# A change to a kernel

A Trainium2 kernel in raw Bass. Each change is traced through the code before it is run; then its result is given, and at the end why.

## The inputs

From the reference program:

~~~python
D_MODEL = 1024
BATCH = 1
SEQ = 1024
DEPTH = 1
SSD_EXPAND = 2
SSD_D_INNER = SSD_EXPAND * D_MODEL
SSD_HEAD_DIM = 64
SSD_N_HEADS = SSD_D_INNER // SSD_HEAD_DIM
SSD_N_GROUPS = 4
SSD_HEADS_PER_GROUP = SSD_N_HEADS // SSD_N_GROUPS
SSD_D_STATE = 128
SSD_CONV_WIDTH = 4
SSD_CHUNK = 128
SSD_CONV_DIM = SSD_D_INNER + 2 * SSD_N_GROUPS * SSD_D_STATE
ATTN_HEAD_DIM = 64
ATTN_N_HEADS = D_MODEL // ATTN_HEAD_DIM
ATTN_N_KV_HEADS = 4
ATTN_REP = ATTN_N_HEADS // ATTN_N_KV_HEADS
ATTN_WINDOW = 128
ATTN_WIDTH = ATTN_N_HEADS * ATTN_HEAD_DIM
KV_WIDTH = ATTN_N_KV_HEADS * ATTN_HEAD_DIM
ROPE_THETA = 10000.0
FFN_D_FF = 2816
FFN_CONV_WIDTH = 3
NORM_EPS = 1e-6
IN_SIZES = (SSD_D_INNER, SSD_CONV_DIM, SSD_N_HEADS, ATTN_WIDTH, KV_WIDTH, KV_WIDTH, D_MODEL, D_MODEL)
IN_PROJ_DIM = sum(IN_SIZES)
kernel_name = "hybrid_ssd_swa_sink_gated_convffn"
~~~

The reference program's inputs, by name, type and shape:

~~~text
x: float32 [1, 1024, 1024]
positions: int32 [1, 1024]
norm_mix_pre_w: float32 [1, 1024]
w_in: float32 [1, 1024, 8736]
ssd_conv_w: float32 [1, 4, 3072]
ssd_conv_b: float32 [1, 3072]
ssd_dt_bias: float32 [1, 32]
ssd_a_log: float32 [1, 32]
ssd_d: float32 [1, 32]
ssd_norm_w: float32 [1, 2048]
ssd_w_out: float32 [1, 2048, 1024]
attn_sinks: float32 [1, 16]
attn_w_out: float32 [1, 1024, 1024]
w_mix_out: float32 [1, 1024, 1024]
norm_mix_post_w: float32 [1, 1024]
norm_ffn_pre_w: float32 [1, 1024]
ffn_w_up: float32 [1, 1024, 5632]
ffn_conv_w: float32 [1, 3, 5632]
ffn_conv_b: float32 [1, 5632]
ffn_w_down: float32 [1, 2816, 1024]
norm_ffn_post_w: float32 [1, 1024]
~~~

## The kernel

This version passes the check below. Parts that the changes do not touch are left out, as marked.

~~~python
from contextlib import ExitStack
import concourse.bass as bass
from concourse import mybir
P = 128
SEQ = 1024
D = 1024
KT = D // P
NT = SEQ // P
HALF = 512
INNER = 2048
NH = 32
NG = 4
HPG = NH // NG
HD = 64
GW = HPG * HD
# ... lines 16 to 18 left out
REP = AH // NG
ROWS = NH + D + 2 * NG * HD
# ... lines 21 to 23 left out
K0 = Q0 + D
V0 = K0 + NG * HD
FF = 2816
FT = FF // P
EPS = 1e-6
# ... lines 29 to 34 stand in the diff
I32 = mybir.dt.int32
ALU = mybir.AluOpType
# ... lines 37 to 49 left out
def hybrid_block_kernel(nc, A, out):
    def scratch(name, shape):
        return nc.dram_tensor(name, shape, F32, kind="Internal").ap()
# ... lines 53 to 56 left out
    gate_s = scratch("gate_s", (2 * KT, P, SEQ))
    o_s = scratch("o_s", (KT, P, SEQ))
    y_s = scratch("y_s", (2 * KT, P, SEQ))
    x2_s = scratch("x2_s", (NT, P, D))
    ff_s = scratch("ff_s", (FT, P, SEQ))
    with ExitStack() as whole:
        def hold(ctx, name, shape, dt=F32):
            return ctx.enter_context(nc.sbuf_tensor(name, shape, dt))
        ident = hold(whole, "ident", [P, P])
        consts_done = whole.enter_context(nc.semaphore("consts_done"))
        with ExitStack() as early:
            utri = hold(early, "utri", [P, P])
            band = hold(early, "band", [P, 3, P])
            ones = hold(early, "ones", [P, P])
            u_hi = hold(early, "u_hi", [P, KT, SEQ], F32R)
            u_lo = hold(early, "u_lo", [P, KT, SEQ], F32R)
            dt_v = hold(early, "dt_v", [P, NT, NH])
            acs = hold(early, "acs", [P, NT, NH])
            ea = hold(early, "ea", [P, NT, NH])
            decay = hold(early, "decay", [P, NT, NH])
            cdecay = hold(early, "cdecay", [P, NT, NH])
            cos_t = hold(early, "cos_t", [P, NT, HD // 2])
            sin_t = hold(early, "sin_t", [P, NT, HD // 2])
            carry = Carry(nc, early)
            front(nc, A, rows_s, acs_s, feat_s, tok_s, ident, utri, band, ones, consts_done, u_hi, u_lo,
# ... lines 82 to 88 stand in the diff
    def __enter__(self):
        self.ctx.__enter__()
# ... lines 91 to 95 left out
    def sb(self, name, shape, dt=F32):
        return self.ctx.enter_context(self.nc.sbuf_tensor(f"{self.tag}_{name}", shape, dt))
    def ps(self, name, shape):
        return self.ctx.enter_context(self.nc.psum_tensor(f"{self.tag}_{name}", shape, F32))
    def sem(self, name):
        self.used.append(self.nc.alloc_semaphore(name=f"{self.tag}_{name}"))
        return self.used[-1]
    def sems(self, name, n):
        return [self.sem(f"{name}{i}") for i in range(n)]
# ... lines 105 to 107 left out
    def __init__(self, eng, sem, base=0):
        self.eng, self.sem, self.n, self.base = eng, sem, 0, base
# ... lines 110 to 115 left out
def matmul3(pe, dst, s_hi, s_lo, m_hi, m_lo, first, last):
    pe.matmul(dst, s_hi, m_hi, start=first, stop=False)
    pe.matmul(dst, s_hi, m_lo, start=False, stop=False)
    return pe.matmul(dst, s_lo, m_hi, start=False, stop=last)
def bcast(ap, n):
    return ap.unsqueeze(2).to_broadcast([ap.shape[0], ap.shape[1], n])
# ... lines 122 to 128 left out
class Carry:
    def __init__(self, nc, ctx):
# ... lines 131 to 142 stand in the diff
            return self.used[-1]
        self.z_in = [sem(f"z_in{i}") for i in range(2)]
        self.g_in = [sem(f"g_in{i}") for i in range(2)]
# ... lines 146 to 152 stand in the diff
          dt_v, acs, ea, decay, cdecay, cos_t, sin_t, carry):
    TAPS = 4
# ... lines 155 to 157 left out
    with Stage(nc, "fr") as s:
# ... lines 159 to 162 left out
        w_row = s.sb("w_row", [P, D])
# ... lines 164 to 166 left out
        w_raw, w_hi, w_lo = carry.g_raw, carry.g_hi, carry.g_lo
        ps_a = s.ps("ps_a", [P, SEQ])
        ps = (ps_a[:], carry.ps[:].rearrange("p a n -> p (a n)"))
# ... lines 170 to 174 left out
        raw = s.sb("raw", [P, NT, NH])
# ... lines 176 to 204 left out
        w_in, f_stored, t_stored = s.sems("w_in", 2), s.sems("f_stored", 2), s.sems("t_stored", 2)
# ... lines 206 to 576 left out
        def _(pe):
# ... lines 578 to 659 left out
            for k in range(KT):
                pe.wait_ge(carry.z_lo_done, k + 1)
                last = matmul3(pe, carry.ps[:, 0], u_hi[:, k, 0:P], u_lo[:, k, 0:P], carry.z_hi[:, k], carry.z_lo[:, k],
                               k == 0, k == KT - 1)
            last.then_inc(carry.z_done, 1)
            pe.wait_ge(carry.g_lo_done, 1)
# ... lines 666 to 668 left out
def mixers(nc, A, rows_s, acs_s, feat_s, tok_s, gate_s, o_s, y_s, ident, utri, band, u_hi, u_lo,
           dt_v, acs, ea, decay, cdecay, cos_t, sin_t, carry):
    R2 = HD // 2
    with Stage(nc, "mx") as s:
        z_hi, z_lo, g_raw, g_hi, g_lo = carry.z_hi, carry.z_lo, carry.g_raw, carry.g_hi, carry.g_lo
        g_out = s.sb("g_out", [P, 2, HALF])
        x_in = s.sb("x_in", [P, 2, GW])
# ... lines 676 to 682 left out
        xdt = s.sb("xdt", [P, GW])
# ... lines 684 to 693 stand in the diff
        d_row = s.sb("d_row", [P, NH])
# ... lines 695 to 719 left out
        z_in, g_in, z_hi_done, z_lo_done = carry.z_in, carry.g_in, carry.z_hi_done, carry.z_lo_done
        g_hi_done, g_lo_done, z_done = carry.g_hi_done, carry.g_lo_done, carry.z_done
        rows_in, norm_in, step_in = s.sem("rows_in"), s.sem("norm_in"), s.sems("step_in", 2)
        z_exp_done, z_used, gate_done, gate_out = (s.sem(n) for n in "z_exp_done z_used gate_done gate_out".split())
        g_stored, y_stored, o_stored = s.sems("g_stored", 2), s.sems("y_stored", 2), s.sems("o_stored", 2)
# ... lines 725 to 731 left out
            s.sem(n) for n in "rotated qk_turned q_ready scored masked max_ready exp_done sink_done p_turned p_ready pv_done o_ready o_turned o_out".split())
# ... lines 733 to 738 stand in the diff
        def _(sp):
            def load_step(g, c):
                j = c % 2
                for dst, src in (
# ... lines 743 to 748 left out
                    (x_in[:, j], tok_s[c, :, bass.ds(g * GW, GW)]),
                    (b_tok[:, j], tok_s[c, :, bass.ds(INNER + g * P, P)]),
                    (bc_f[:, j], feat_s.rearrange("(b g) p n -> g p b n", b=2)[g, :, :, c * P:(c + 1) * P]),
                ):
                    sp.dma_start(dst, src).then_inc(step_in[j], 16)
            def load_z(g, q):
                if q >= 2:
                    sp.wait_ge(z_lo_pool, 4 * g + (2 * q - 6))
                sp.dma_start(carry.z_raw(q), A["w_z"][g, :, 2 * q:2 * q + 2]).then_inc(z_in[q % 2], 16)
            def group(g, first, last):
                if not first:
# ... lines 760 to 769 stand in the diff
                            load_z(g + 1, q)
# ... lines 771 to 781 left out
            for dst, src in ((d_row, "d_row"), (sinks, "sink_row")):
                sp.dma_start(dst[:], A[src].partition_broadcast(P)).then_inc(rows_in, 16)
# ... lines 784 to 789 left out
        def _(pool):
            def group(g, first, last):
# ... lines 792 to 815 left out
                for c in range(NT):
# ... lines 817 to 842 left out
                    elif not last:
                        for k in range(4):
                            pool.wait_ge(z_hi_done, KT * g + (KT + k + 1))
# ... lines 846 to 859 stand in the diff
                if not opening:
                    act.wait_ge(y_stored[j], before)
                act.activation(y_t[:, j], ps_e[:].rearrange("p (a n) -> p a n", a=4), ACT.Copy).then_inc(y_out, 1)
                act.wait_ge(o_turned, n + 1)
                if not opening:
                    act.wait_ge(o_stored[j], before)
                act.activation(o_t[:, j], ps_f[:, 0:2 * P].rearrange("p (a n) -> p a n", a=2), ACT.Copy).then_inc(o_out, 1)
                act.wait_ge(y_out, n + 1)
                act.dma_start(y_s[bass.ds(4 * g, 4), :, c * P:(c + 1) * P].rearrange("a p n -> p a n"),
                              y_t[:, j]).then_inc(y_stored[j], 16)
                act.wait_ge(o_out, n + 1)
                act.dma_start(o_s[bass.ds(2 * g, 2), :, c * P:(c + 1) * P].rearrange("a p n -> p a n"),
                              o_t[:, j]).then_inc(o_stored[j], 16)
            def split_z(g, k):
                q = k // 2
                act.wait_ge(z_in[q % 2], 16 * (2 * g + q // 2 + 1))
                act.activation(z_hi[:, k], carry.z_raw(q)[:, k % 2], ACT.Copy).then_inc(z_hi_done, 1)
            def split_gate(w, use):
                act.wait_ge(g_in[w], 16 * (use + 1))
                act.activation(g_hi[:, w], g_raw[:, w], ACT.Copy).then_inc(g_hi_done, 1)
            def group(g, first, last):
                for c in range(NT):
                    j, n = c % 2, NT * g + c
                    opening = first and c == 0
                    act.wait_ge(z_done, n + 1)
# ... lines 885 to 892 left out
                    act.activation(q_t[:], ps_a[:, 0:2 * P].rearrange("p (a n) -> p a n", a=2), ACT.Copy)
                    act.activation(k_t[:, j], ps_a[:, 2 * P:3 * P], ACT.Copy).then_inc(q_ready, 1)
                    if opening:
# ... lines 896 to 904 stand in the diff
                    if not opening:
# ... lines 906 to 911 stand in the diff
                        ins = act.activation(sc[:, r, 0:keys], sc[:, r, 0:keys], ACT.Exp, bias=negm[:, r:r + 1],
# ... lines 913 to 918 left out
                    act.activation(g_out[:, j], ps_g[:], ACT.Copy).then_inc(gate_out, 1)
                    act.wait_ge(gate_out, n + 1)
                    act.dma_start(gate_s[4 * g + c // 2, :, j * HALF:(j + 1) * HALF], g_out[:, j]).then_inc(g_stored[j], 16)
# ... lines 922 to 928 left out
                    act.activation(p_t[:, :, 0:b], ps_s[:].rearrange("p a b (k n) -> p (a b) k n", n=P)[:, :, 0:b],
                                   ACT.Copy).then_inc(p_ready, 1)
# ... lines 931 to 937 left out
            group(0, True, False)
# ... lines 939 to 944 stand in the diff
                    act.wait_ge(sems[j], 16 * NG * NT // 2)
        @block.vector
        def _(dve):
            def split_z(g, k):
                dve.wait_ge(z_hi_done, KT * g + k + 1)
                dve.tensor_tensor(z_lo[:, k], carry.z_raw(k // 2)[:, k % 2], z_hi[:, k].bitcast(F32), ALU.subtract).then_inc(z_lo_done, 1)
            def split_gate(w, u):
                dve.wait_ge(g_hi_done, u + 1)
                dve.tensor_tensor(g_lo[:, w], g_raw[:, w], g_hi[:, w].bitcast(F32), ALU.subtract).then_inc(g_lo_done, 1)
# ... lines 954 to 961 left out
            def group(g, first, last):
# ... lines 963 to 967 left out
                for c in range(NT):
# ... lines 969 to 976 left out
                    dve.wait_ge(cb_done, n + 1)
# ... lines 978 to 985 stand in the diff
                    if not opening:
# ... lines 987 to 1000 left out
                    dve.tensor_tensor(mx[:, 1], sink, mx[:, 0], ALU.subtract).then_inc(max_ready, 1)
                    dve.wait_ge(z_sig_done, n + 1)
                    dve.tensor_tensor(silu[:], ps_z[:], silu[:], ALU.mult).then_inc(z_used, 1)
# ... lines 1004 to 1046 left out
        def _(pe):
            def gate(g, c, ks, opening):
                j, w = c % 2, (c // 2) % 2
                if ks[0] == 0:
                    pe.wait_ge(g_lo_done, 4 * g + c // 2 + 1)
                    if not opening:
                        pe.wait_ge(gate_out, NT * g + c)
# ... lines 1054 to 1058 left out
            def z(g, c, ks, opening):
                if ks[0] == 0 and not opening:
                    pe.wait_ge(z_used, NT * g + c)
# ... lines 1062 to 1068 left out
                if ks[-1] == KT - 1:
                    last.then_inc(z_done, 1)
            def next_z(g, c, last, ks):
                if c < NT - 1:
# ... lines 1073 to 1078 stand in the diff
                for r in range(REP):
                    for b in range(blocks):
# ... lines 1081 to 1100 left out
            def group(g, first, last_group):
                for c in range(NT):
# ... lines 1103 to 1125 left out
                    for r in range(REP):
                        lo = (r % 2) * HD
# ... lines 1128 to 1149 left out
                    for r in range(REP):
                        for b in range(keys // P):
                            last = pe.transpose(ps_s[:, r // 2, r % 2, b * P:(b + 1) * P], sc[:, r, b * P:(b + 1) * P], ident[:])
                    last.then_inc(p_turned, 1)
                    next_z(g, c, last_group, range(3, KT))
            group(0, True, False)
# ... lines 1156 to 1164 stand in the diff
    PB = 2 * NBK
    PAIRS = KT // 2
# ... lines 1167 to 1184 stand in the diff
        pre = at("pre", 160, [P, D])
        merged = at("merged", 164, [P, KT, SEQ])
        x_t = merged[:, 0:2]
# ... lines 1188 to 1192 left out
        v, r0, tmp, r = (at(n, 205.5 + i / 16, [P, 2, TH]) for i, n in enumerate(("v", "r0", "tmp", "r")))
# ... lines 1194 to 1230 left out
        ps = s.ps("ps", [P, 3, D])
        ps_t = s.ps("ps_t", [P, KT, P])
        ps_f = ps_t[:].rearrange("p (j t) n -> p j t n", j=2)
        bank = [ps[:, n // 2, (n % 2) * HALF:(n % 2 + 1) * HALF] for n in range(6)]
        ps_p1, ps_p6, ps_p2, ps_p4, ps_p3, ps_p5 = bank
        ps_p7 = ps_t[:, 0:KT // 2].rearrange("p k n -> p (k n)")
        up_a, up_b = ps[:, 1], ps[:, 2]
        junk = ps[:, 1, 0:HALF]
        s_in, sig_in = s.sems("s_in", 3), s.sems("sig_in", 2)
        s_hi_done, s_lo_done, sig_done, merge_done, scaled, out_done, o_free = (
            s.sem(n) for n in "s_hi_done s_lo_done sig_done merge_done scaled out_done o_free".split())
        rows_in, m_in, x_in, stored = s.sem("rows_in"), s.sems("m_in", 3), s.sems("x_in", 2), s.sems("stored", 2)
        c_hi_done, c_lo_done, m_hi_done, m_lo_done, mix_done, sq_done, v_ready, r0_ready = (
# ... lines 1244 to 1249 stand in the diff
        first_hi_done, first_lo_done, op_hi_done, op_lo_done, t_ready = (
            s.sem(n) for n in "first_hi_done first_lo_done op_hi_done op_lo_done t_ready".split())
# ... lines 1252 to 1256 left out
        first_in, raw_in = s.sems("first_in", 2), s.sems("raw_in", 2)
        f_in, g_in = s.sems("f_in", 6), s.sems("g_in", 7)
        dw_in, dw_hi_done, dw_lo_done = s.sems("dw_in", 2), s.sem("dw_hi_done"), s.sem("dw_lo_done")
# ... lines 1260 to 1266 left out
        x_tiles = A["x"].rearrange("(t p) d -> t p d", p=P)
        out_tiles = out.rearrange("(t p) d -> t p d", p=P)
        N_OPS, N_PRODUCTS, N_SUMS = 7, 7, 4
# ... lines 1270 to 1277 stand in the diff
        a11 = h_hi[:, LO, 0:HALF], h_lo[:, LO, 0:HALF]
        a12 = h_hi[:, HI, 0:HALF], h_lo[:, HI, 0:HALF]
        a22 = h_hi[:, HI, HALF:SEQ], h_lo[:, HI, HALF:SEQ]
        s3 = h_hi[:, LO, HALF:SEQ], h_lo[:, LO, HALF:SEQ]
# ... lines 1282 to 1285 left out
        def raw(odd):
# ... lines 1287 to 1310 left out
        FIRST = ((0, e_f[:], 0), (4, h_f[:, 1, LO, 0:HALF], 1), (8, s2_f[:], 2), (12, h_f[:, 1, LO, HALF:SEQ], 3),
# ... lines 1312 to 1330 left out
        def ps_d(q, j):
            return ps[:, 2 if q % 2 else 0, j * HALF:(j + 1) * HALF]
# ... lines 1333 to 1338 left out
        def row_tile(ap):
            return ap.rearrange("p (a b c) -> p a b c", a=2, b=4)
# ... lines 1341 to 1348 stand in the diff
                    sp.wait_ge(out_done, n - 1)
# ... lines 1350 to 1356 stand in the diff
            def load_x(t):
                if t >= 2:
# ... lines 1359 to 1361 left out
            def load_pair(i, odd):
                for dst, f in zip(raw(odd), (2 * i, 2 * i + 1)):
                    sp.dma_start(dst, A["w_up"][f]).then_inc(raw_in[odd], 16)
# ... lines 1365 to 1368 left out
            def store_ff(i):
                sp.wait_ge(ff_done, i + 1)
                sp.dma_start(ff_s[bass.ds(i, 1)].rearrange("a p n -> p (a n)"), fo[:]).then_inc(ff_stored, 16)
            def load_down(m):
# ... lines 1373 to 1377 left out
                    sp.wait_ge(t_ready, N_SUMS * LAST)
                else:
# ... lines 1380 to 1395 stand in the diff
                load_x(t)
            sp.wait_ge(out_done, MERGE)
            sp.dma_start(post[:], A["mix_post_row"].partition_broadcast(P)).then_inc(rows_in, 16)
            sp.dma_start(pre[:], A["ffn_pre_row"].partition_broadcast(P)).then_inc(rows_in, 16)
            sp.dma_start(cw[:], A["ffn_conv"]).then_inc(cw_in, 16)
# ... lines 1401 to 1427 left out
        def _(pool):
            def sums(t):
# ... lines 1430 to 1432 left out
                pool.tensor_tensor(h0[:, LO, c], s1_f[:, :, c], h0[:, LO, c], ALU.subtract).then_inc(s2_ready, 1)
                pool.wait_ge(s2_ready, t - TH + 1)
                pool.tensor_tensor(h0[:, HI, c], h0[:, HI, c], h0[:, LO, c], ALU.subtract).then_inc(s4_ready, 1)
            def weight_sums(i, odd):
                raw_b, raw_a = raw(odd)
                pool.wait_ge(raw_in[odd], raw_count(i, odd))
                pool.tensor_tensor(t_f[:, 0], raw_b[:, LO], raw_a[:, LO], ALU.subtract).then_inc(t_ready, 1)
                pool.wait_ge(t_ready, N_SUMS * i - (N_SUMS - 1))
                pool.tensor_tensor(t_f[:, 1], raw_b[:, HI], t_f[:, 0], ALU.subtract).then_inc(t_ready, 1)
            def more_weight_sums(i, odd):
                raw_b, raw_a = raw(odd)
# ... lines 1444 to 1453 stand in the diff
                if t > TH:
                    sums(t - 1)
# ... lines 1456 to 1468 left out
            for g in (0, 1, 2, 3, 5, 4):
                k, place, n = FIRST[g]
# ... lines 1471 to 1475 left out
                pool.dma_start(place, ff_s[k:k + place.shape[1], :, 0:HALF].rearrange("k p n -> p k n")).then_inc(f_in[g], 16)
# ... lines 1477 to 1490 left out
        def _(act):
# ... lines 1492 to 1553 left out
            def split_ff(h, k):
                if k == LAST:
                    act.wait_ge(ff_done, FT)
                else:
                    act.wait_ge((g_in if h else f_in)[group_of(SECOND if h else FIRST, k)], 16)
                if k == LAST and not h:
                    act.wait_ge(product_done, N_PRODUCTS * (LAST - 1) + 5)
                act.activation(down_part(True, k), ff_of(h, k), ACT.Copy).then_inc(f_hi_done, 1)
# ... lines 1562 to 1568 left out
            def copy_out(q, j):
# ... lines 1570 to 1575 left out
                act.activation(d_f[:, j], ps_d(q, j), ACT.Copy).then_inc(f_out, 1)
            def root(h):
                act.wait_ge(fv_ready, h + 1)
                act.activation(tmp[:, h], v[:, h], ACT.Ln).then_inc(ln_done, 1)
# ... lines 1580 to 1610 stand in the diff
                act.wait_ge(merge_done, n + 1)
                if n + 2 < MERGE:
                    split_merge(n + 2)
            sigmoid(MERGE - 1)
# ... lines 1615 to 1619 left out
            act.activation(a_hi[:], w_raw[:, 1], ACT.Copy).then_inc(first_hi_done, 1)
            act.wait_ge(first_in[0], 16)
            act.wait_ge(c_lo_done, KT)
            act.activation(b_hi[:], w_raw[:, 0], ACT.Copy).then_inc(first_hi_done, 1)
# ... lines 1624 to 1706 left out
        def _(dve):
# ... lines 1708 to 1800 left out
            def split_ff(h, k):
                dve.wait_ge(f_hi_done, h * FT + k + 1)
                dve.tensor_tensor(down_part(False, k), ff_of(h, k), down_part(True, k).bitcast(F32),
                                  ALU.subtract).then_inc(f_lo_done, 1)
            def to_tokens(f):
# ... lines 1806 to 1809 left out
                place = by_features(h, f % KT).rearrange("p (t c) -> p t c", c=P)
                dve.tensor_tensor(place, ps_f[:, j], f_post[:, (f % KT) * P:(f % KT + 1) * P].unsqueeze(1).to_broadcast([P, TH, P]),
                                  ALU.mult).then_inc(t_out, 1)
            def down_rstd(h):
                dve.wait_ge(fsq_done, KT * (h + 1))
                do(dve.tensor_reduce(v[:, h], ssq[:, h], AX, ALU.add))
                dve.tensor_scalar(v[:, h], v[:, h], 1.0 / D, EPS, ALU.mult, ALU.add).then_inc(fv_ready, 1)
# ... lines 1817 to 1821 left out
            def output(h, t):
# ... lines 1823 to 1837 stand in the diff
            def gate(n):
                f, j = n % KT, n % 2
                dve.wait_ge(sig_done, n + 1)
                if n < MERGE - 1:
                    dve.wait_ge(merge_done, n + 1)
# ... lines 1843 to 1863 stand in the diff
                if n + 2 < MERGE:
                    split_merge(n + 2)
# ... lines 1866 to 1868 left out
            gate(MERGE - 1)
            split_merged(KT - 1)
            dve.wait_ge(first_hi_done, 1)
            dve.tensor_tensor(a_lo[:], w_raw[:, 1], a_hi[:].bitcast(F32), ALU.subtract).then_inc(first_lo_done, 1)
            dve.wait_ge(first_hi_done, 2)
            dve.tensor_tensor(b_lo[:], w_raw[:, 0], b_hi[:].bitcast(F32), ALU.subtract).then_inc(first_lo_done, 1)
            dve.wait_ge(rows_in, 32)
            for t in range(NT):
                j, y = t % 2, y_t[:, t % 3]
                rstd(t, 0)
                dve.scalar_tensor_tensor(y, ps[:, mix_slot(t)], stat[:, 0, t, 5:6], post[:], ALU.mult, ALU.mult).then_inc(y_ready, 1)
# ... lines 1880 to 1973 left out
        def _(pe):
            def turn(t):
# ... lines 1976 to 1979 left out
                for k in range(KT):
                    last = pe.transpose(ps_t[:, k], y_t[:, t % 3, k * P:(k + 1) * P], ident[:])
                last.then_inc(turned, 1)
# ... lines 1983 to 1990 stand in the diff
                for k in ks:
# ... lines 1992 to 2030 left out
            def turn_down(f):
# ... lines 2032 to 2035 left out
                for t in range(TH):
                    last = pe.transpose(ps_f[:, f % 2, t], d_f[:, f % 2, t * P:(t + 1) * P], ident[:])
# ... lines 2038 to 2065 stand in the diff
                    last = merge(MERGE - 1, k, h)
                last.then_inc(o_free, 1)
            for t in range(NT):
                if t == 1:
                    pe.wait_ge(out_done, MERGE - 1)
                if t == 2:
                    pe.wait_ge(out_done, MERGE)
                if t >= 3:
                    pe.wait_ge(y_ready, t - 2)
                for k in range(KT):
                    if t == 0:
                        pe.wait_ge(c_lo_done, k + 1)
                        pe.wait_ge(m_lo_done, k + 1)
# ... lines 2079 to 2151 left out
        "w_gate": tiles(w[:, gate_0:], P),
# ... lines 2153 to 2160 left out
        "w_attn_out": tiles(attn_w_out[0], P),
# ... lines 2162 to 2182 left out
~~~

## The check

Each version is built for the chip and then run in the instruction-level simulator with its race detector on. The run must end, and the outputs must be finite and agree with the reference within bounds. A version can fail by a data race, a semaphore race, a deadlock, NaN or inf, wrong values, a read of memory that it has not written, or a refusal by the build. The simulator fills memory that was never written with NaN and refuses most reads of bytes that still belong to an earlier tile. The race detector takes semaphore waits and drains, with what follows from them, as order. Queue order serves between TensorE's matmuls and transposes, except in the row-tile case below; on another engine it does not order a compute instruction's write after an earlier compute instruction's read, whatever the distance. It also counts as data races, when nothing orders them, two engines on one PSUM bank and 32-partition quadrant, reads included; two matmuls from different row tiles of one tiling mode into one bank and quadrant; and two Pool instructions in which different Q7 cores both read or both write the same 16 partitions, the cores being counted from each operand's start partition. A wait on an engine's compute instruction covers its earlier compute instructions. Most reads of SBUF or PSUM bytes last written under another tensor's name are refused, padding included.

## Change 1, to the kernel above

~~~diff
--- before.py
+++ after.py
@@ -29,6 +29,8 @@
 NEG = -1.0e30
 MAGIC = 1.5 * 2.0 ** 23
 FAR = 4096.0
+EARLY = 4
+BASE = 17408
 EXP_MOST = 1.0e18
 F32 = mybir.dt.float32
 F32R = mybir.dt.float32r
@@ -82,7 +84,7 @@
                   dt_v, acs, ea, decay, cdecay, cos_t, sin_t, carry)
             mixers(nc, A, rows_s, acs_s, feat_s, tok_s, gate_s, o_s, y_s, ident, utri, band, u_hi, u_lo,
                    dt_v, acs, ea, decay, cdecay, cos_t, sin_t, carry)
-        late(nc, A, gate_s, o_s, y_s, x2_s, ff_s, out, ident)
+        late(nc, A, gate_s, o_s, y_s, x2_s, ff_s, out, ident, carry)
 class Stage:
     def __init__(self, nc, tag):
         self.nc, self.tag, self.ctx, self.used = nc, tag, ExitStack(), []
@@ -131,12 +133,16 @@
         def hold(name, shape, dt=F32):
             return ctx.enter_context(nc.sbuf_tensor(name, shape, dt))
         self.raw = hold("raw_pieces", [P, 2, (KT // 2) * RW])
+        hold("spare", [P, 672])
         self.z_w = hold("z_w", [P, 2, KT, GW], F32R)
         self.z_hi, self.z_lo = self.z_w[:, 0], self.z_w[:, 1]
         self.g_raw = hold("g_raw", [P, 2, KT, P])
         self.g_hi = hold("g_hi", [P, 2, KT, P], F32R)
         self.g_lo = hold("g_lo", [P, 2, KT, P], F32R)
         self.ps = ctx.enter_context(nc.psum_tensor("ps_zg", [P, 2, HALF], F32))
+        self.o_raw = nc.alloc_sbuf_tensor_at("o_raw", [P, EARLY, D], F32, offset=BASE + 104 * 1024)
+        self.out_hi = nc.alloc_sbuf_tensor_at("out_hi", [P, KT, P], F32R, offset=BASE + 81 * 1024 + 256)
+        self.out_lo = nc.alloc_sbuf_tensor_at("out_lo", [P, KT, P], F32R, offset=BASE + 124 * 1024)
         self.used = []
         def sem(name):
             self.used.append(nc.alloc_semaphore(name=f"carry_{name}"))
@@ -146,7 +152,9 @@
         self.z_hi_done, self.z_lo_done, self.z_done = sem("z_hi_done"), sem("z_lo_done"), sem("z_done")
         self.g_hi_done, self.g_lo_done = sem("g_hi_done"), sem("g_lo_done")
     def z_raw(self, q):
-        return self.raw[:, q % 2, 0:2 * GW].rearrange("p (k n) -> p k n", n=GW)
+        return self.raw[:, q % 2, GW:3 * GW].rearrange("p (k n) -> p k n", n=GW)
+    def o_part(self, low, k):
+        return self.z_w[:, low, 2 * k:2 * k + 2].rearrange("p a n -> p (a n)")
     def row_raw(self, h):
         return self.raw[:, h % 2].rearrange("p (k n) -> p k n", n=RW)
 def front(nc, A, rows_s, acs_s, feat_s, tok_s, ident, utri, band, ones, consts_done, u_hi, u_lo,
@@ -684,10 +692,10 @@
         xdec = s.sb("xdec", [P, GW])
         xd = s.sb("xd", [P, GW])
         state = s.sb("state", [P, GW])
-        kept = carry.raw[:, 0, 2 * GW:3 * GW]
+        kept = carry.raw[:, 0, 0:GW]
         y1 = s.sb("y1", [P, GW])
         silu = s.sb("silu", [P, GW])
-        yn = carry.raw[:, 1, 2 * GW:3 * GW]
+        yn = carry.raw[:, 1, 0:GW]
         y_t = s.sb("y_t", [P, 2, 4, P])
         stat = s.sb("stat", [P, 6])
         norm_row = s.sb("norm_row", [P, GW])
@@ -733,6 +741,8 @@
         dve_own, pool_own, act_own = s.sem("dve_own"), s.sem("pool_own"), s.sem("act_own")
         one_ready, z_min_done, z_ln_done, z_sig_done = (s.sem(n) for n in "one_ready z_min_done z_ln_done z_sig_done".split())
         z_lo_pool = s.sem("z_lo_pool")
+        o_in, o_hi_done, o_lo_done = s.sems("o_in", EARLY), s.sem("o_hi_done"), s.sem("o_lo_done")
+        out_w_hi_done, out_w_lo_done = s.sem("out_w_hi_done"), s.sem("out_w_lo_done")
         block = s.block()
         LOADS = 8
         @block.sync
@@ -760,10 +770,17 @@
                     sp.wait_ge(yn_ready, NT * g)
                 sp.dma_start(norm_row[:], A["ssd_norm_row"][bass.ds(g * GW, GW)].partition_broadcast(P)).then_inc(norm_in, 16)
                 for c in range(NT):
-                    if c % 2 == 0 and not (last and c >= 4):
+                    if c % 2 == 0:
                         u = 4 * g + c // 2
+                        src = A["w_attn_out"][u + 2 - 2 * KT] if last and c >= 4 else A["w_gate"][u + 2]
                         sp.wait_ge(g_lo_done, u + 1)
-                        sp.dma_start(g_raw[:, (c // 2) % 2], A["w_gate"][u + 2]).then_inc(g_in[(c // 2) % 2], 16)
+                        sp.dma_start(g_raw[:, (c // 2) % 2], src).then_inc(g_in[(c // 2) % 2], 16)
+                    if last and c == NT - 1:
+                        sp.wait_ge(z_done, NG * NT)
+                        for j in range(2):
+                            sp.wait_ge(o_stored[j], 16 * EARLY * NT // 4)
+                        for k in range(EARLY):
+                            sp.dma_start(carry.o_raw[:, k], o_s[k]).then_inc(o_in[k], 16)
                     if c == 1 and not last:
                         sp.wait_ge(z_lo_done, 4 * g + KT)
                         for q in range(2):
@@ -846,14 +863,25 @@
                             pool.tensor_tensor(z_lo[:, k], carry.z_raw(k // 2)[:, k % 2], z_hi[:, k].bitcast(F32),
                                                ALU.subtract).then_inc(z_lo_pool, 1)
                 assert own.n == OWN
+            def split_o(k):
+                pool.wait_ge(o_hi_done, k + 1)
+                pool.tensor_tensor(carry.o_part(1, k), carry.o_raw[:, k], carry.o_part(0, k).bitcast(F32),
+                                   ALU.subtract).then_inc(o_lo_done, 1)
             pool.memset(one[:], 1.0).then_inc(one_ready, 1)
             OWN = 1 + 5 * NT
             group(0, True, False)
             with pool.Fori(1, NG - 1) as g:
                 group(g, False, False)
             group(NG - 1, False, True)
+            for k in range(EARLY):
+                split_o(k)
         @block.scalar
         def _(act):
+            def split_o(k):
+                if k == 0:
+                    act.wait_ge(z_done, NG * NT)
+                act.wait_ge(o_in[k], 16)
+                act.activation(carry.o_part(0, k), carry.o_raw[:, k], ACT.Copy).then_inc(o_hi_done, 1)
             def outputs(g, c, opening):
                 n, j, before = NT * g + c, c % 2, 16 * (4 * g + c // 2)
                 act.wait_ge(y_turned, n + 1)
@@ -896,9 +924,14 @@
                         act.wait_ge(one_ready, 1)
                     act.wait_ge(z_min_done, n + 1)
                     act.activation(silu[:], silu[:], ACT.Ln, bias=one[:]).then_inc(z_ln_done, 1)
-                    if c % 2 == 1 and not (last and c == NT - 1):
+                    if c % 2 == 1:
                         act.wait_ge(gate_done, n)
                         split_gate((c // 2 + 1) % 2, 2 * g + (c // 2 + 1) // 2)
+                    if last and c == NT - 2:
+                        act.wait_ge(g_in[1], 16 * (KT + 1))
+                        act.activation(carry.out_hi[:], g_raw[:, 1], ACT.Copy).then_inc(out_w_hi_done, 1)
+                    if last and c == NT - 1:
+                        split_o(0)
                     if c == NT - 1 and not last:
                         for k in range(4):
                             split_z(g + 1, k)
@@ -906,6 +939,8 @@
                         outputs(g if c else g - 1, (c - 1) % NT, first and c <= 2)
                     act.wait_ge(z_ln_done, n + 1)
                     act.activation(silu[:], silu[:], ACT.Exp, scale=-1.0).then_inc(z_sig_done, 1)
+                    if last and c == NT - 1:
+                        split_o(1)
                     act.wait_ge(max_ready, n + 1)
                     keys = P if c == 0 else 2 * P
                     for r in range(REP):
@@ -939,6 +974,8 @@
             with act.Fori(1, NG - 1) as g:
                 group(g, False, False)
             group(NG - 1, False, True)
+            for k in range(2, EARLY):
+                split_o(k)
             outputs(NG - 1, NT - 1, False)
             for sems in (g_stored, y_stored, o_stored):
                 for j in range(2):
@@ -978,8 +1015,12 @@
                     if not opening:
                         dve.wait_ge(mix_ready, n)
                     dve.tensor_tensor(cbm[:], ps_d[:, 0:P], utri[:], ALU.mult).then_inc(cbm_ready, 1)
-                    if c % 2 == 1 and not (last and c == NT - 1):
+                    if c % 2 == 1:
                         split_gate((c // 2 + 1) % 2, 4 * g + c // 2 + 1)
+                    if last and c == NT - 2:
+                        dve.wait_ge(out_w_hi_done, 1)
+                        dve.tensor_tensor(carry.out_lo[:], g_raw[:, 1], carry.out_hi[:].bitcast(F32),
+                                          ALU.subtract).then_inc(out_w_lo_done, 1)
                     keys, start = (P, 1) if c == 0 else (2 * P, 0 if j else 1)
                     mask = band[:, start:start + keys // P].rearrange("p b k -> p (b k)").unsqueeze(1)
                     dve.wait_ge(scored, n + 1)
@@ -1073,6 +1114,16 @@
                     z(g, c + 1, ks, False)
                 elif not last:
                     z(g + 1, 0, ks, False)
+            def merge(k):
+                pe.wait_ge(o_lo_done, k + 1)
+                if k == 0:
+                    pe.wait_ge(g_lo_done, 2 * KT + 1)
+                for h in range(2):
+                    if k == 0:
+                        pe.wait_ge(gate_out if h else z_used, NG * NT)
+                    cols = slice(h * HALF, (h + 1) * HALF)
+                    matmul3(pe, carry.ps[:, h], g_hi[:, 0, k], g_lo[:, 0, k], carry.o_part(0, k)[:, cols],
+                            carry.o_part(1, k)[:, cols], k == 0, False)
             def values(g, c):
                 pe.wait_ge(p_ready, NT * g + c + 1)
                 j, blocks = c % 2, 1 if c == 0 else 2
@@ -1156,9 +1207,13 @@
             with pe.Fori(1, NG - 1) as g:
                 group(g, False, False)
             group(NG - 1, False, True)
+            merge(0)
             values(NG - 1, NT - 1)
+            merge(1)
             turn_outputs(NG - 1, NT - 1, False)
-def late(nc, A, gate_s, o_s, y_s, x2_s, ff_s, out, ident):
+            for k in range(2, EARLY):
+                merge(k)
+def late(nc, A, gate_s, o_s, y_s, x2_s, ff_s, out, ident, carry):
     TAPS = 3
     BLK = ((0, 5), (5, 6), (11, 6), (17, 5))
     NBK = len(BLK)
@@ -1167,18 +1222,20 @@
     TH = NT // 2
     KH = KT // 2
     MERGE = 3 * KT
+    SRCS = MERGE - EARLY
     LAST = FT - 1
-    LATE = 17408
     with Stage(nc, "lt") as s:
         def at(name, kb, shape, dt=F32):
-            return nc.alloc_sbuf_tensor_at(f"lt_{name}", shape, dt, offset=LATE + int(kb * 1024))
+            return nc.alloc_sbuf_tensor_at(f"lt_{name}", shape, dt, offset=BASE + int(kb * 1024))
         h_hi = at("h_hi", 0, [P, KT, SEQ], F32R)
         h_lo = at("h_lo", 32, [P, KT, SEQ], F32R)
         h_f = at("h_f", 0, [P, 2, KT, SEQ])
         w_hi = at("w_hi", 64, [P, 2, KT, P], F32R)
         w_lo = at("w_lo", 72, [P, 2, KT, P], F32R)
-        m_hi = at("m_hi", 80, [P, KT, D], F32R)
-        m_lo = at("m_lo", 112, [P, KT, D], F32R)
+        out_w = (carry.g_hi[:, 0], carry.g_lo[:, 0]), (carry.out_hi[:], carry.out_lo[:])
+        m_places = ((80, 84), (120, 124), (128, 132), (136, 140)) + tuple((88 + 4 * k, 104 + 4 * k) for k in range(EARLY))
+        m_hi = [at(f"m_hi{k}", place[0], [P, D], F32R) for k, place in enumerate(m_places)]
+        m_lo = [at(f"m_lo{k}", place[1], [P, D], F32R) for k, place in enumerate(m_places)]
         y_t = at("y_t", 144, [P, 3, D])
         sig = at("sig", 156, [P, 2, SEQ])
         post = at("post", 156, [P, D])
@@ -1244,6 +1301,7 @@
             s.sem(n) for n in "c_hi_done c_lo_done m_hi_done m_lo_done mix_done sq_done v_ready r0_ready".split())
         y_ready, x2_ready, h_ready, turned, h_hi_done, h_lo_done, act_own, dve_own = (
             s.sem(n) for n in "y_ready x2_ready h_ready turned h_hi_done h_lo_done act_own dve_own".split())
+        o_used = s.sem("o_used")
         cw_in, w_in, w_hi_done, w_lo_done = s.sem("cw_in"), s.sems("w_in", 2), s.sem("w_hi_done"), s.sem("w_lo_done")
         h0_done, a22_kept, s3_ready, s1_ready, s2_ready, s4_ready, s3_hi_done, s3_lo_done, sum_hi_done, sum_lo_done = (
             s.sem(n) for n in "h0_done a22_kept s3_ready s1_ready s2_ready s4_ready s3_hi_done s3_lo_done sum_hi_done sum_lo_done".split())
@@ -1270,8 +1328,19 @@
         def merge_w(n):
             return A["w_attn_out"][n] if n < KT else A["w_ssd_out"][2 * (n % KT) + n // KT - 1]
         def operand(n):
-            hi, lo = (m_hi, m_lo) if n // KT == 1 else (h_hi, h_lo)
-            return hi[:, n % KT], lo[:, n % KT]
+            if n < EARLY:
+                return carry.o_part(0, n), carry.o_part(1, n)
+            if n // KT == 1:
+                return m_hi[n % KT][:], m_lo[n % KT][:]
+            return h_hi[:, n % KT], h_lo[:, n % KT]
+        def next_srcs(n):
+            if n < 2 or n == KT - 2:
+                return range(0)
+            if n < KT - 2:
+                return range(KT + n - 2, KT + n - 1)
+            return range(KT + EARLY, 2 * KT) if n == KT - 1 else range(KT + n, KT + n + 1)
+        def merge_bank(n):
+            return carry.ps[:].rearrange("p a n -> p (a n)") if n == 0 else ps[:, n % 2]
         def mix_slot(t):
             return (t + 2) % 3
         LO, HI = slice(0, KH), slice(KH, KT)
@@ -1341,8 +1410,8 @@
         @block.sync
         def _(sp):
             def load_merge(n):
-                if n >= 2:
-                    sp.wait_ge(w_lo_done, n - 1)
+                if n >= 4:
+                    sp.wait_ge(w_lo_done, n - 3)
                 sp.dma_start(w_raw[:, n % 2], merge_w(n)).then_inc(w_in[n % 2], 16)
             def load_sig(n):
                 if n >= 2:
@@ -1350,7 +1419,7 @@
                 sp.dma_start(sig[:, n % 2], gate_s[KT + n if n < KT else n % KT]).then_inc(sig_in[n % 2], 16)
             def load_mix(k):
                 if k < 3:
-                    sp.wait_ge(s_lo_done, MERGE - 2 + k)
+                    sp.wait_ge(s_lo_done, SRCS - (SRCS - 1 - k) % 3)
                 else:
                     sp.wait_ge(m_lo_done, k - 2)
                 sp.dma_start(y_t[:, k % 3], A["w_mix"][:, k]).then_inc(m_in[k % 3], 16)
@@ -1380,16 +1449,16 @@
                     sp.wait_ge(dw_lo_done, m - 1)
                 sp.dma_start(w_raw[:, m % 2, 0:n], A["w_down"][2 * (q % PAIRS) + j, :, k0:k0 + n]).then_inc(dw_in[m % 2], 16)
             for n in range(2):
-                load_merge(n)
-            for n in range(2):
+                load_merge(n + 2)
                 load_sig(n)
             for n in range(2, MERGE):
                 if n >= 2 * KT:
                     load_mix(n - 2 * KT)
-                load_merge(n)
+                if n >= 4:
+                    load_merge(n)
                 load_sig(n)
             for j in range(2):
-                sp.wait_ge(w_lo_done, MERGE - 1 + j)
+                sp.wait_ge(w_lo_done, MERGE - 3 + j)
                 sp.dma_start(w_raw[:, j], A["w_up"][j]).then_inc(first_in[j], 16)
             sp.wait_ge(c_lo_done, 2)
             for t in range(2):
@@ -1444,10 +1513,11 @@
                 pool.tensor_tensor(t_f[:, 2], raw_b[:, LO], raw_b[:, HI], ALU.subtract).then_inc(t_ready, 1)
                 pool.wait_ge(t_ready, N_SUMS * i - 2)
                 pool.tensor_tensor(sum_4(odd), raw_a[:, HI], t_f[:, 1], ALU.subtract).then_inc(t_ready, 1)
-            for n in range(MERGE):
-                if n >= 3:
-                    pool.wait_ge(s_lo_done, n - 2)
-                pool.dma_start(y_t[:, n % 3], o_s[n] if n < KT else y_s[n - KT]).then_inc(s_in[n % 3], 16)
+            for m in range(SRCS):
+                n = m + EARLY
+                if m >= 3:
+                    pool.wait_ge(s_lo_done, m - 2)
+                pool.dma_start(y_t[:, m % 3], o_s[n] if n < KT else y_s[n - KT]).then_inc(s_in[m % 3], 16)
             for t in range(NT):
                 pool.wait_ge(x2_ready, t + 1)
                 pool.dma_start(x2_s[t], x_t[:, t % 2]).then_inc(stored[t % 2], 16)
@@ -1580,31 +1650,37 @@
                 act.wait_ge(ln_done, h + 1)
                 act.activation(r0[:, h], tmp[:, h], ACT.Exp, scale=-0.5).then_inc(fr0_ready, 1)
             def split_merge(n):
-                act.wait_ge(w_in[n % 2], 16 * (n // 2 + 1))
+                act.wait_ge(w_in[n % 2], 16 * (n // 2))
                 act.activation(w_hi[:, n % 2], w_raw[:, n % 2], ACT.Copy).then_inc(w_hi_done, 1)
             def split_src(n):
-                act.wait_ge(s_in[n % 3], 16 * (n // 3 + 1))
-                act.activation(operand(n)[0], y_t[:, n % 3], ACT.Copy).then_inc(s_hi_done, 1)
+                m = n - EARLY
+                act.wait_ge(s_in[m % 3], 16 * (m // 3 + 1))
+                act.activation(operand(n)[0], y_t[:, m % 3], ACT.Copy).then_inc(s_hi_done, 1)
             def sigmoid(n):
                 act.wait_ge(sig_in[n % 2], 16 * (n // 2 + 1))
                 act.activation(sig[:, n % 2], sig[:, n % 2], ACT.Sigmoid).then_inc(sig_done, 1)
             def split_mix(k):
                 act.wait_ge(m_in[k % 3], 16 * (k // 3 + 1))
-                act.activation(m_hi[:, k], y_t[:, k % 3], ACT.Copy).then_inc(m_hi_done, 1)
+                act.activation(m_hi[k][:], y_t[:, k % 3], ACT.Copy).then_inc(m_hi_done, 1)
             def split_merged(k):
                 act.wait_ge(out_done, 2 * KT + k + 1)
                 act.wait_ge(o_free, k + 1)
                 act.activation(h_hi[:, k], merged[:, k], ACT.Copy).then_inc(c_hi_done, 1)
-            split_merge(0)
-            split_src(0)
-            split_merge(1)
-            for n in range(1, KT):
+            for n in range(EARLY, KT):
                 split_src(n)
+            for n in range(2):
+                split_merge(n + 2)
             for n in range(2 * KT):
                 sigmoid(n)
-                split_src(KT + n)
-                act.wait_ge(merge_done, n + 1)
-                split_merge(n + 2)
+                if n == 2:
+                    act.wait_ge(merge_done, 2)
+                if n == KT - 1:
+                    act.wait_ge(o_used, 1)
+                for src in next_srcs(n):
+                    split_src(src)
+                if n >= 2:
+                    act.wait_ge(merge_done, n + 1)
+                    split_merge(n + 2)
             for n in range(2 * KT, MERGE - 1):
                 sigmoid(n)
                 split_mix(n - 2 * KT)
@@ -1823,15 +1899,16 @@
                 dve.scalar_tensor_tensor(tokens_of(h, t), tokens_of(h, t), r[:, h, t:t + 1], residual(h, t), ALU.mult,
                                          ALU.add).then_inc(out_ready, 1)
             def split_merge(n):
-                dve.wait_ge(w_hi_done, n + 1)
+                dve.wait_ge(w_hi_done, n - 1)
                 dve.tensor_tensor(w_lo[:, n % 2], w_raw[:, n % 2], w_hi[:, n % 2].bitcast(F32), ALU.subtract).then_inc(w_lo_done, 1)
             def split_src(n):
                 hi, lo = operand(n)
-                dve.wait_ge(s_hi_done, n + 1)
-                dve.tensor_tensor(lo, y_t[:, n % 3], hi.bitcast(F32), ALU.subtract).then_inc(s_lo_done, 1)
+                m = n - EARLY
+                dve.wait_ge(s_hi_done, m + 1)
+                dve.tensor_tensor(lo, y_t[:, m % 3], hi.bitcast(F32), ALU.subtract).then_inc(s_lo_done, 1)
             def split_mix(k):
                 dve.wait_ge(m_hi_done, k + 1)
-                dve.tensor_tensor(m_lo[:, k], y_t[:, k % 3], m_hi[:, k].bitcast(F32), ALU.subtract).then_inc(m_lo_done, 1)
+                dve.tensor_tensor(m_lo[k][:], y_t[:, k % 3], m_hi[k][:].bitcast(F32), ALU.subtract).then_inc(m_lo_done, 1)
             def split_merged(k):
                 dve.wait_ge(c_hi_done, k + 1)
                 dve.tensor_tensor(h_lo[:, k], merged[:, k], h_hi[:, k].bitcast(F32), ALU.subtract).then_inc(c_lo_done, 1)
@@ -1843,21 +1920,22 @@
                 else:
                     dve.wait_ge(o_free, KT)
                 if n < KT:
-                    dve.tensor_tensor(merged[:, f], sig[:, j], ps[:, j], ALU.mult).then_inc(out_done, 1)
+                    dve.tensor_tensor(merged[:, f], sig[:, j], merge_bank(n), ALU.mult).then_inc(out_done, 1)
                 else:
                     dve.tensor_tensor(sig[:, j], sig[:, j], ps[:, j], ALU.mult).then_inc(scaled, 1)
                     dve.wait_ge(scaled, n - KT + 1)
                     dve.wait_ge(out_done, n - KT + 1)
                     dve.tensor_tensor(merged[:, f], merged[:, f], sig[:, j], ALU.add).then_inc(out_done, 1)
-            split_merge(0)
-            split_src(0)
-            split_merge(1)
-            for n in range(1, KT):
+            for n in range(EARLY, KT):
                 split_src(n)
+            for n in range(2):
+                split_merge(n + 2)
             for n in range(2 * KT):
-                split_src(KT + n)
+                for src in next_srcs(n):
+                    split_src(src)
                 gate(n)
-                split_merge(n + 2)
+                if n >= 2:
+                    split_merge(n + 2)
             for n in range(2 * KT, MERGE - 1):
                 split_mix(n - 2 * KT)
                 gate(n)
@@ -1983,8 +2061,8 @@
             def mix(t, k):
                 for h in range(2):
                     last = matmul3(pe, ps[:, mix_slot(t), h * HALF:(h + 1) * HALF], h_hi[:, k, t * P:(t + 1) * P],
-                                   h_lo[:, k, t * P:(t + 1) * P], m_hi[:, k, h * HALF:(h + 1) * HALF],
-                                   m_lo[:, k, h * HALF:(h + 1) * HALF], k == 0, k == KT - 1)
+                                   h_lo[:, k, t * P:(t + 1) * P], m_hi[k][:, h * HALF:(h + 1) * HALF],
+                                   m_lo[k][:, h * HALF:(h + 1) * HALF], k == 0, k == KT - 1)
                 if k == KT - 1:
                     last.then_inc(mix_done, 1)
             def product(bank, w, block, start, stop, ks=range(KH)):
@@ -2038,28 +2116,37 @@
                 last.then_inc(f_turned, 1)
             def merge(n, k, h):
                 hi, lo = operand(n - n % KT + k)
-                return matmul3(pe, ps[:, n % 2, h * HALF:(h + 1) * HALF], w_hi[:, n % 2, k], w_lo[:, n % 2, k],
+                weights = (out_w[n][0][:, k], out_w[n][1][:, k]) if n < 2 else (w_hi[:, n % 2, k], w_lo[:, n % 2, k])
+                return matmul3(pe, merge_bank(n)[:, h * HALF:(h + 1) * HALF], *weights,
                                hi[:, h * HALF:(h + 1) * HALF], lo[:, h * HALF:(h + 1) * HALF], k == 0, k == KT - 1)
-            for k in range(KT):
+            for k in range(EARLY):
+                for h in range(2):
+                    merge(1, k, h)
+            for k in range(EARLY, KT):
                 for n in range(2):
-                    if k == 0:
-                        pe.wait_ge(w_lo_done, n + 1)
                     if n == 0:
-                        pe.wait_ge(s_lo_done, k + 1)
+                        pe.wait_ge(s_lo_done, k - EARLY + 1)
                     for h in range(2):
                         last = merge(n, k, h)
                     if k == KT - 1:
                         last.then_inc(merge_done, 1)
             for n in range(2, MERGE - 1):
-                pe.wait_ge(w_lo_done, n + 1)
+                pe.wait_ge(w_lo_done, n - 1)
                 pe.wait_ge(out_done, n - 1)
-                if n % KT == 0:
-                    pe.wait_ge(s_lo_done, n + KT)
+                if n == 2 * KT:
+                    pe.wait_ge(s_lo_done, SRCS)
+                if n == KT - 1:
+                    for h in range(2):
+                        for k in range(EARLY):
+                            last = merge(n, k, h)
+                    last.then_inc(o_used, 1)
                 for h in range(2):
-                    for k in range(KT):
+                    for k in range(EARLY if n == KT - 1 else 0, KT):
+                        if n == KT and h == 0:
+                            pe.wait_ge(s_lo_done, KT - EARLY + k + 1)
                         last = merge(n, k, h)
                 last.then_inc(merge_done, 1)
-            pe.wait_ge(w_lo_done, MERGE)
+            pe.wait_ge(w_lo_done, MERGE - 2)
             pe.wait_ge(out_done, MERGE - 2)
             for k in range(KT):
                 for h in range(2):
~~~

### Trace

1. The hunks in order.
- Constants: `EARLY = 4`, `BASE = 17408` (the old `LATE`). `late` gains `carry`.
- `Carry`: a 2688-byte `spare`, and three fixed-address tensors, `o_raw`, `out_hi`, `out_lo`. `z_raw` moves to `GW:3*GW`; `kept` and `yn` move to `0:GW`. `o_part` views `z_w`.
- `mixers`, SP: two further `g_raw` loads (`w_attn_out[0]`, `[1]`) and four `o_raw` loads.
- `mixers`, Pool, Act, DVE: `split_o`, a 17th gate split, and the `out_hi`/`out_lo` split.
- `mixers`, PE: `merge(0..3)` into `carry.ps`.
- `late`: `m_hi`/`m_lo` become lists at `m_places`; sources start at 4; weights 0 and 1 come from `out_w`; bank 0 is `carry.ps`; the weight and source counts are shifted; `o_used` is new.

2. Addresses, in KiB from `BASE`. From `utri` to `sin_t` the sizes are 0.5+1.5+0.5+32+32+5+2 = 73.5. The raw pieces take 32·RW bytes; RW is in lines left out. `ROWS` = 32+1024+512 = 1568, and 1568/4 = 392 would give 12.25. With `spare` at 2.625 the sum before `z_w` is 88.375. If `utri` starts 0.375 below `BASE` (ident just below it), `z_w` lands at 88. The allocator's start is not printed, but 672 words fits exactly this. Then `z_w` is 88–120, `g_raw` 120–128, `g_hi` 128–136, `g_lo` 136–144.

3. Do the fixed tensors fall exactly on what they overlay? `o_raw` 104–120 is `z_w[:, 1]`, so `o_part(1, k)` coincides with `o_raw[:, k]` at 104+4k. `out_lo` 124–128 is `g_raw[:, 1]`. Both subtractions are exact in-place updates. `out_hi` 81.25–85.25 is `z_raw(1)`: raw starts at 73.125, its second half at 79.25, and `yn` ends at 81.25. The layout is consistent, subject to the unseen start.

4. Is `z_w` free when the o data arrives? SP has `sp.wait_ge(z_done, NG * NT)`, 32, one per chunk, so the last z matmul has finished. Act waits for the same before `o_part(0, 0)`. PE's own waits order the earlier z writers before it. `o_stored[j]` must reach 16·4·8/4 = 128: eight stores per j, groups 0 and 1, hence o_s[0..3]. Each store waits for the preceding one on its slot through `before`, so 128 cannot be met early. Closed.

5. Gate counts. At group 3, c=4: u=14, slot 0, `w_attn_out[0]` after `g_lo_done` 15. At c=6: u=15, slot 1, `w_attn_out[1]` after 16. Act at c=7: w=0, use=6+2=8, `g_in[0]` ≥ 144, the ninth load. DVE waits `g_hi_done` 17 and raises `g_lo_done` to 17, which `merge(0)` needs (2·8+1). `out_hi` waits `g_in[1]` ≥ 16·9, also the ninth load. Slot 0 of `g_hi` was last used at c=5, and act waits `gate_done` 31. Closed.

6. Can the c=6 wait of act deadlock? Its load is the first item of SP's c=6 pass, so SP must have left c=5. SP's step waits are left out; a two-slot prefetch would wait on chunk 5 or earlier, which act has already served. DVE's `out_w_hi_done` wait sits after act's copy and nothing printed closes a circle.

7. Tail of `mixers`. PE `merge(0)` waits `o_lo_done` 1, which Pool raises after its chunk 31. Could Pool's chunk 31 need `values(31)`, issued after `merge(0)`? Pool cannot touch PSUM (the Trainium skill's PSUM page), so it cannot evacuate that product, and it had no epilogue; its other waits are partly unseen. Act performs `split_o(0)` and `split_o(1)` inside c=7, so `merge(1)` waits behind no act wait on `y_turned` 32. `split_o(2)` and `(3)` run before `outputs(31)`, and the merges for them come after `turn_outputs`. No circle.

8. PSUM. `merge(0)` waits `z_used` 32 for half 0 and `gate_out` 32 for half 1; act's earlier reads of z precede DVE's `z_used` through `z_sig_done`. k=0 starts each bank and k=1..3 accumulate. `values` and `turn_outputs` write other banks. The Trainium skill's PSUM page says a start clears its own bank only, so the open group survives.

9. Crossing into `late`. `carry.ps` is the first PSUM allocation printed, two banks; `ps[:, 0]` is the first two banks of `late`. If they coincide, n=0 continues k=4..7 under name `ps_zg`, DVE reads the same name through `merge_bank(0)`, and n=2 overwrites as `ps` after `out_done` 1. n=1 runs k=0..3 then 4..7 in `ps[:, 1]`. Nothing in `late` before that writes 80–144. Names agree: `o_part` was written as `z_w`, `out_w` as `g_hi`, `g_lo`, `out_hi`, `out_lo`.

10. Weight counts. The first split is n=2: `w_in[0]` ≥ 16·1, `w_hi_done` 1, PE `w_lo_done` 1. `load_merge(4)` waits 1 and reuses slot 0, correct. `split_merge(n + 2)` follows `merge_done` n+1. The end is n=23, count 22 = MERGE−2; the `w_up` loads wait 21 and 22. Closed.

11. Source order. `EARLY..7`, then n=2..5 give 8..11, n=7 gives 12..15, n=8..15 give 16..23: all 20 in Pool's order. m0..m3 overlay `out_hi`, `g_raw`, `g_hi`, `g_lo`; act waits `merge_done` 2 first. m4..m7 overlay `o_part`; act waits `o_used`, raised after merge 7's k=0..3 in both halves. DVE's low halves follow `s_hi_done`. `h_hi[:, 4]` is rewritten at n=12, after `merge_done` 12.

12. Does n=7 hang? Act waits `o_used`; PE's merge 7 needs `w_lo_done` 6 (split at n=5) and `out_done` 6 (gate 5). Both precede. The four sources cycle through three `y_t` slots; Pool's m=11 waits `s_lo_done` 9, raised by DVE before `gate(7)`. At n=8, k waits 5+k, matching m=4+k. At n=16 the wait is 20. `load_mix` waits 19, 20, 18 for slots 0, 1, 2, whose last m are 18, 19, 17. Closed.

13. `z_raw` at `GW:3*GW` now reaches row pieces 1 to 3 instead of 0 to 2 if loaded in `front`. Whether that load waits for the whole half is in lines left out.

14. Space grows by 2688 bytes; the totals for `front` and `mixers` cannot be formed.

15. No printed line yields a fault. The riskiest access is the overwrite of `o_part` by m4..m7, closed by `act.wait_ge(o_used, 1)`. The remaining risks are unseen: the allocator start, the front load wait, and fixed-address tensors over held ones. The forecast is a pass.

Verdict before the run: it passes the check (chance of passing: 76 in 100).

### Result

The version passed the check. It also gave the right result on a Trainium2 chip.

## Why change 1 passed

A near version read memory that it had not written, or went out of bounds:

~~~text
RuntimeError: Attempt to read data for sbuf tensor lt_w1_hi_9633 (id: 97) accessed memory that's potentially conflicting with
  - raw_pieces (line 133, 
~~~

From that version to this one (the hunks that bear on the fault; 9 others are left out):

~~~diff
--- before.py
+++ after.py
@@ -140,4 +141,7 @@
         self.g_lo = hold("g_lo", [P, 2, KT, P], F32R)
         self.ps = ctx.enter_context(nc.psum_tensor("ps_zg", [P, 2, HALF], F32))
+        self.o_raw = nc.alloc_sbuf_tensor_at("o_raw", [P, EARLY, D], F32, offset=BASE + 104 * 1024)
+        self.out_hi = nc.alloc_sbuf_tensor_at("out_hi", [P, KT, P], F32R, offset=BASE + 81 * 1024 + 256)
+        self.out_lo = nc.alloc_sbuf_tensor_at("out_lo", [P, KT, P], F32R, offset=BASE + 124 * 1024)
         self.used = []
         def sem(name):
@@ -152,8 +156,4 @@
     def o_part(self, low, k):
         return self.z_w[:, low, 2 * k:2 * k + 2].rearrange("p a n -> p (a n)")
-    def out_w(self, low):
-        if low:
-            return self.g_raw[:, 1].bitcast(F32R)
-        return self.raw[:, 1, GW:3 * GW].rearrange("p (k n) -> p k n", n=P).bitcast(F32R)
     def row_raw(self, h):
         return self.raw[:, h % 2].rearrange("p (k n) -> p k n", n=RW)
@@ -930,5 +930,5 @@
                     if last and c == NT - 2:
                         act.wait_ge(g_in[1], 16 * (KT + 1))
-                        act.activation(carry.out_w(0), g_raw[:, 1], ACT.Copy).then_inc(out_w_hi_done, 1)
+                        act.activation(carry.out_hi[:], g_raw[:, 1], ACT.Copy).then_inc(out_w_hi_done, 1)
                     if last and c == NT - 1:
                         split_o(0)
@@ -1020,5 +1020,5 @@
                     if last and c == NT - 2:
                         dve.wait_ge(out_w_hi_done, 1)
-                        dve.tensor_tensor(carry.out_w(1), g_raw[:, 1], carry.out_w(0).bitcast(F32),
+                        dve.tensor_tensor(carry.out_lo[:], g_raw[:, 1], carry.out_hi[:].bitcast(F32),
                                           ALU.subtract).then_inc(out_w_lo_done, 1)
                     keys, start = (P, 1) if c == 0 else (2 * P, 0 if j else 1)
@@ -1234,8 +1233,5 @@
         w_hi = at("w_hi", 64, [P, 2, KT, P], F32R)
         w_lo = at("w_lo", 72, [P, 2, KT, P], F32R)
-        o_hi = at("o_hi", 88, [P, EARLY, D], F32R)
-        o_lo = at("o_lo", 104, [P, EARLY, D], F32R)
-        out_w = ((at("w0_hi", 128, [P, KT, P], F32R), at("w0_lo", 136, [P, KT, P], F32R)),
-                 (at("w1_hi", 81.25, [P, KT, P], F32R), at("w1_lo", 124, [P, KT, P], F32R)))
+        out_w = (carry.g_hi[:, 0], carry.g_lo[:, 0]), (carry.out_hi[:], carry.out_lo[:])
         m_places = ((80, 84), (120, 124), (128, 132), (136, 140)) + tuple((88 + 4 * k, 104 + 4 * k) for k in range(EARLY))
         m_hi = [at(f"m_hi{k}", place[0], [P, D], F32R) for k, place in enumerate(m_places)]
@@ -1334,5 +1330,5 @@
         def operand(n):
             if n < EARLY:
-                return o_hi[:, n], o_lo[:, n]
+                return carry.o_part(0, n), carry.o_part(1, n)
             if n // KT == 1:
                 return m_hi[n % KT][:], m_lo[n % KT][:]
@@ -1344,4 +1340,6 @@
                 return range(KT + n - 2, KT + n - 1)
             return range(KT + EARLY, 2 * KT) if n == KT - 1 else range(KT + n, KT + n + 1)
+        def merge_bank(n):
+            return carry.ps[:].rearrange("p a n -> p (a n)") if n == 0 else ps[:, n % 2]
         def mix_slot(t):
             return (t + 2) % 3
~~~

The easiest place to break is the handover from `mixers` to `late`: the same bytes are used across the boundary, and the check refuses most reads of bytes last written under another tensor's name. That rule is the check's, and the message shows it.

In the near version act wrote the second weight's high half through `carry.out_w(0)`, a view of `carry.raw`, so the bytes belonged to `raw_pieces`. `late` then read them through `at("w1_hi", 81.25, ...)`. The message names exactly this pair, `lt_w1_hi` and `raw_pieces`. In the version above, the first matmul of `late`, in `merge(1, k, h)` with k = 0, takes that weight as its stationary operand; the near version's loop is not printed.

Here act writes `carry.out_hi[:]`, and `out_w = (carry.g_hi[:, 0], carry.g_lo[:, 0]), (carry.out_hi[:], carry.out_lo[:])` reads it back under the same name. `operand(n)` likewise returns `carry.o_part` for n below 4, and `merge_bank(0)` returns `carry.ps`. The near version's `lt_o_hi` and `lt_w0_hi` reads would likely have been refused next (not run); how it used bank 0 is not printed.

Reuse of those bytes is ordered as well: `act.wait_ge(merge_done, 2)` guards m0 to m3 and `act.wait_ge(o_used, 1)` guards m4 to m7.

The trace in hindsight. The forecast was right. Step 9 decided it: "Names agree: `o_part` was written as `z_w`, `out_w` as `g_hi`, `g_lo`, `out_hi`, `out_lo`". Steps 11 and 12 close the reuse; the 20 sources, the waits 19, 20, 18 and the weight count 22 recount correctly.



Step 2 rested on a guessed RW of 392 and an unseen allocator start; the result agrees with that layout. Step 6 rested on SP's left-out step waits, step 7 on Pool's partly unseen waits, step 9 on `ps[:, 0]` sharing banks with `carry.ps`, and steps 13 and 14 on left-out lines. The pass settles that none of these fails the check. The closing step named `o_used` as the riskiest point, whereas the near run failed on the naming that step 9 covered.

To carry over. When on-chip data is carried from one stage into the next by overlaying addresses, check for each operand, PSUM included, that the first read uses the tensor name that last wrote those bytes, and that each later overlay is ordered after the last reader, by a wait, a drain or what follows from them.
